# A change to a kernel

A Trainium2 kernel in raw Bass. Each change is traced through the code before it is run; then its result is given, and at the end why.

## The inputs

From the reference program:

~~~python
D_MODEL = 1024
BATCH = 1
SEQ = 256
DEPTH = 2
DEC_BATCH = 1
DEC_SEQ = 64
PAST_LEN = 256
CHUNK = 64
MLA_HEADS = 8
Q_RANK = 256
KV_RANK = 256
NOPE_DIM = 64
ROPE_DIM = 32
V_DIM = 64
ROPE_THETA = 10000.0
Q_BLOCK = 128
ATTN_SCALE = (NOPE_DIM + ROPE_DIM) ** -0.5
MLSTM_HEADS = 4
MLSTM_DH = 128
MLSTM_WIDTH = MLSTM_HEADS * MLSTM_DH
GMLP_GROUPS = 4
GMLP_DG = 128
GMLP_WIDTH = GMLP_GROUPS * GMLP_DG
GMLP_CHUNK = 128
BRANCH_WIDTH = 512
N_BRANCH = 3
N_EXPERTS = 16
N_GROUPS = 4
EXPERTS_PER_GROUP = N_EXPERTS // N_GROUPS
TOP_K = 2
D_EXPERT = 256
D_SHARED = 256
DN_ALPHA = (2 * DEPTH) ** 0.25
DN_BETA = (8 * DEPTH) ** -0.25
EPS = 1e-5
IN_SIZES = (Q_RANK, KV_RANK, ROPE_DIM, MLSTM_WIDTH, MLSTM_WIDTH, MLSTM_WIDTH,
            MLSTM_HEADS, MLSTM_HEADS, MLSTM_WIDTH, GMLP_WIDTH, GMLP_WIDTH, N_BRANCH * D_MODEL)
D_IN = sum(IN_SIZES)
FGATE_OFF = sum(IN_SIZES[:7])
kernel_name = 'streaming_hybrid_mla_mlstm_gmlp_moe'
~~~

The reference program's inputs, by name, type and shape:

~~~text
x_prompt: float32 [1, 256, 1024]
x_sample: float32 [1, 64, 1024]
cache_mla_ckv: float32 [2, 1, 256, 256]
cache_mla_krope: float32 [2, 1, 256, 32]
state_mlstm_c: float32 [2, 1, 4, 128, 128]
state_mlstm_n: float32 [2, 1, 4, 128]
state_mlstm_m: float32 [2, 1, 4]
w_in: float32 [2, 1024, 6696]
b_in: float32 [2, 6696]
q_norm_g: float32 [2, 256]
kv_norm_g: float32 [2, 256]
w_uq: float32 [2, 256, 768]
w_ukv: float32 [2, 256, 1024]
gmlp_ln_g: float32 [2, 512]
gmlp_ln_b: float32 [2, 512]
gmlp_ws: float32 [2, 4, 128, 128]
gmlp_bs: float32 [2, 4, 128]
w_branch: float32 [2, 3, 512, 1024]
w_out: float32 [2, 1024, 1024]
ln1_g: float32 [2, 1024]
ln1_b: float32 [2, 1024]
router_w: float32 [1024, 16]
router_b: float32 [16]
moe_w_gate: float32 [2, 16, 1024, 256]
moe_w_up: float32 [2, 16, 1024, 256]
moe_w_down: float32 [2, 16, 256, 1024]
shared_w_gate: float32 [2, 1024, 256]
shared_w_up: float32 [2, 1024, 256]
shared_w_down: float32 [2, 256, 1024]
ln2_g: float32 [2, 1024]
ln2_b: float32 [2, 1024]
~~~

## The kernel

This version passes the check below. Parts that the changes do not touch are left out, as marked.

~~~python
from contextlib import ExitStack
import concourse.bass as bass
import numpy as np
from concourse import mybir
F32, F16 = mybir.dt.float32, mybir.dt.float16
ALU = mybir.AluOpType
ACT = mybir.ActivationFunctionType
AXX = mybir.AxisListType.X
P = 128
DM, L = 1024, 2
TP, TS, PAST = 256, 64, 256
T = TP + TS
KD = DM // P
HEADS, NOPE, ROPE, VD, RANK = 8, 64, 32, 64, 256
MH, DH, CH = 4, 128, 64
NCH = T // CH
GW = 512
EXPERTS, GROUPS, PER_GROUP, DE = 16, 4, 4, 256
ALPHA = (2 * L) ** 0.25
EPS = 1e-5
ATT_SCALE = (NOPE + ROPE) ** -0.5
KSCALE = DH ** -0.5
NEG = -1e30
MROW = NOPE + ROPE
KATT = MROW + 2
KEYS = PAST + T
KH = KEYS // 2
WS = 64.0
XS = 4.0
UN = 1.0 / (WS * XS)
# ... lines 31 to 35 left out
CAP = 112
# ... lines 37 to 39 left out
RAW = 8
BLK = 8 * P
FRONT = 9
M0, MPER = FRONT, 8
A0, NATT = M0 + MH * MPER, 16
# ... lines 45 to 58 left out
    def __init__(self, ctx, nc, name, per, before=0):
        self.sem, self.per, self.before = ctx.enter_context(nc.semaphore(name)), per, before
    def value(self, layer, n):
        return layer * self.per + (n + self.before)
def build_trunk(nc, d):
    with ExitStack() as ctx:
        def sb(name, shape, dt=F32):
            return ctx.enter_context(nc.sbuf_tensor(name, shape, dt))
        def sig(name, per, before=0):
            return Signal(ctx, nc, name, per, before)
        w32 = sb("w32", [P, RAW, BLK])
        whi = sb("whi", [P, SLOTS, BLK], F16)
        wlo = sb("wlo", [P, SLOTS, BLK], F16)
        xT = sb("xT", [P, KD * T])
# ... lines 73 to 75 left out
        acc = sb("acc", [P, KD * T])
# ... lines 77 to 99 left out
        gvt = arena_b[:, 12 * T:12 * T + 3 * GW].rearrange("p (i n) -> p i n", i=3)
# ... lines 101 to 108 left out
        rows = sb("rows", [P, 4 * GW])
        ws_t = sb("ws_t", [P, 4 * P])
        c_init = sb("c_init", [P, MH * (DH + 1)])
        m_init = sb("m_init", [MH, L])
        rw = sb("rw", [P, KD, EXPERTS])
        rw_hi = sb("rw_hi", [P, KD, EXPERTS], F16)
        rw_lo = sb("rw_lo", [P, KD, EXPERTS], F16)
        rb = sb("rb", [P, 3, EXPERTS])
        cosT = sb("cosT", [P, T])
        sinT = sb("sinT", [P, T])
        ident = sb("ident", [P, P])
# ... lines 120 to 122 left out
        mmask = sb("mmask", [P, T])
        scan_keep = sb("scan_keep", [MH, T])
        bs_bc = sb("bs_bc", [P, 4 * P])
        mats16 = sb("mats16", [P, 3, P], F16)
        slot_no = sb("slot_no", [P, CAP])
        exp_sel = sb("exp_sel", [P, EXPERTS * P], F16)
        rank4 = sb("rank4", [P, 3, GROUPS])
        rank16 = sb("rank16", [P, 3, EXPERTS])
        acc3 = acc[:, :].rearrange("p (n t) -> p n t", t=T)
# ... lines 132 to 140 left out
        kr_t = front3[0:ROPE, 18:20, :]
        kr = sb("kr", [MROW, KEYS])[NOPE:MROW, :]
# ... lines 143 to 161 left out
        cache = c_st[:, :, :].rearrange("p c n -> p (c n)")[:, 0:2 * PAST]
# ... lines 163 to 168 left out
        k_att = [a[:, 0:4 * KEYS].rearrange("p (n t) -> p n t", t=KEYS) for a in (acc, arena_c)]
# ... lines 170 to 180 left out
        rp = sb("rp", [P, 3 * GROUPS, 6])
        rg = sb("rg", [P, 8, 3, GROUPS])
        gate_hi, gate_lo = (f16_a[:, OT0 + GROUPS * (T + n * CAP):][:, 0:GROUPS * CAP] for n in range(2))
        gate32 = hout[0:EXPERTS, :]
        gt_hi = sb("gt_hi", [P, 3, EXPERTS], F16)
        gt_lo = sb("gt_lo", [P, 3, EXPERTS], F16)
        gm16 = sb("gm16", [P, 3, GROUPS], F16)
        place = sb("place", [P, 3, GROUPS])
        most = sb("most", [P, 1])
        most_i = sb("most_i", [P, 1], mybir.dt.int32)
        ht, h1, h2 = mq, mk, mo
# ... lines 192 to 197 stand in the diff
        stored = sig("stored", 16 * 4, 1)
        c_stored = sig("c_stored", 32 * MH, 1)
        consts_set = sig("consts_set", 0)
        ws_masked = sig("ws_masked", 1)
        layer_in = sig("layer_in", 16 * 5)
        rows_fr = sig("rows_fr", 16)
        hi_done = sig("hi_done", NB)
        lo_done = sig("lo_done", NB)
        blk_done = sig("blk_done", NB)
        x_hi = sig("x_hi", 2 * KD, KD)
        x_split = sig("x_split", 2 * KD, KD)
# ... lines 209 to 266 left out
        m_lo = sig("m_lo", KD)
        acc_pre = sig("acc_pre", 2)
# ... lines 269 to 273 left out
        ln_mean = sig("ln_mean", 2)
        ln_ps = sig("ln_ps", 2)
        ln_musq = sig("ln_musq", 2)
# ... lines 277 to 279 left out
        rw_h = sig("rw_h", 1)
# ... lines 281 to 299 left out
        yg_hi = sig("yg_hi", 2 * GROUPS)
        yg_lo = sig("yg_lo", 2 * GROUPS, 2)
        e_silu = sig("e_silu", EXPERTS)
        e_free = sig("e_free", EXPERTS, 2)
        e_prod = sig("e_prod", EXPERTS, 2)
        e_hi = sig("e_hi", EXPERTS)
        e_lo = sig("e_lo", EXPERTS)
        sums = sig("sums", 8)
        gb_ps = sig("gb_ps", EXPERTS)
        u_tanh = sig("u_tanh", 2 * (EXPERTS + 1))
        u_free = sig("u_free", 2 * (EXPERTS + 1))
# ... lines 311 to 317 stand in the diff
            return bank[4 + c if c < 3 else (O0 + c) % 4]
        def gate_index(a):
            return a - 2 if a < 4 else a - 4
        def item_bank(i):
            return bank[(A0 + i) % 4]
        def item_done(l, hf, n):
            if n == 3:
                return blk_done.sem, blk_done.value(l, A0 + 4 * hf + 1)
            if n == QKV - 1:
                return blk_done.sem, blk_done.value(l, A0 + 4 * hf + 2)
            return qkv_ps.sem, qkv_ps.value(l, hf * 9 + (n + 1 if n < 3 else n))
# ... lines 329 to 340 left out
            return z_ev.sem, z_ev.value(l, i + 12)
        block = ctx.enter_context(nc.Block())
        @block.sync
        def _(sp):
            H = KD // 2 * T
            def load(n):
                sp.dma_start(w32[:, n % RAW, :], d["w"][n * P:(n + 1) * P, :]
                             ).then_inc(loaded[n % RAW].sem, 16)
            load(0)
            sp.dma_start(xT[:, 0:H], d["x"][:, 0:H]).then_inc(x_in.sem, 16)
            sp.dma_start(xT[:, H:KD * T], d["x"][:, H:KD * T]).then_inc(x_in2.sem, 16)
# ... lines 352 to 367 stand in the diff
                             kv_out[:, :, :].rearrange("p k t -> p (k t)")).then_inc(stored.sem, 16)
                sp.wait_ge(kr_done.sem, kr_done.value(l, 1))
                sp.dma_start(d["kr_out"][bass.ds(l * ROPE, ROPE), :], kr[:, PAST:KEYS]
                             ).then_inc(stored.sem, 16)
                sp.wait_ge(r_arg.sem, r_arg.value(l, 1))
                sp.dma_start(d["m_out"][bass.ds(l * MH, MH), :], m_at[:, :]).then_inc(stored.sem, 16)
            def key_rows(l):
                sp.wait_ge(c_lo.sem, c_lo.value(l, 3))
                sp.dma_start(k_att[0][NOPE:MROW, :, :], kr.unsqueeze(1).broadcast_to([ROPE, 4, KEYS])
                             ).then_inc(rows_0.sem, 16)
                sp.dma_start(k_att[0][MROW:KATT, :, :],
                             d["att_mask"][:, T:T + KEYS].unsqueeze(1).broadcast_to([2, 4, KEYS])
                             ).then_inc(rows_0.sem, 16)
            def query_rows(l):
                sp.wait_ge(num_ps.sem, num_ps.value(l, MH))
                sp.dma_start(q_att[MROW:KATT, :, :, :].rearrange("p h n t -> p (h n) t"),
                             d["att_mask"][:, 0:T].unsqueeze(1).broadcast_to([2, 8, T])
                             ).then_inc(rows_0.sem, 16)
            def key_rows_1(l):
                sp.wait_ge(sp_ps.sem, sp_ps.value(l, MH))
                sp.wait_ge(g_done.sem, g_done.value(l, MH))
                sp.dma_start(k_att[1][NOPE:MROW, :, :], kr.unsqueeze(1).broadcast_to([ROPE, 4, KEYS])
                             ).then_inc(rows_1.sem, 16)
                sp.dma_start(k_att[1][MROW:KATT, :, :],
                             d["att_mask"][:, T:T + KEYS].unsqueeze(1).broadcast_to([2, 4, KEYS])
                             ).then_inc(rows_1.sem, 16)
            def layer_load(l):
                sp.wait_ge(vg_done.sem, vg_done.value(l - 1, MH))
                sp.dma_start(rows[:, :], d["rows"][bass.ds(l, 1), :].broadcast_to([P, 4 * GW])
                             ).then_inc(rows_fr.sem, 16)
                sp.wait_ge(sp_ps.sem, sp_ps.value(l - 1, MH))
                sp.dma_start(ws_t[:, :], d["ws_t"][bass.ds(l * P, P), :]).then_inc(layer_in.sem, 16)
                sp.wait_ge(g_done.sem, g_done.value(l - 1, MH))
                sp.dma_start(bs_bc[:, :], d["bs_row"][bass.ds(l, 1), :].broadcast_to([P, 4 * P])
                             ).then_inc(layer_in.sem, 16)
                sp.wait_ge(st_done.sem, st_done.value(l - 1, MH))
                sp.dma_start(c_init[:, :], d["c_init"][bass.ds(l * P, P), :]).then_inc(layer_in.sem, 16)
                sp.wait_ge(rows_1.sem, rows_1.value(l - 1, 16 * 2))
                sp.dma_start(kr[:, 0:PAST], d["krope"][bass.ds(l * ROPE, ROPE), :]
                             ).then_inc(layer_in.sem, 16)
                sp.wait_ge(num_ps.sem, num_ps.value(l - 1, MH))
                sp.wait_ge(c_stored.sem, c_stored.value(l - 1, 32 * MH))
                sp.dma_start(cache, d["cache"][bass.ds(l * P, P), :]).then_inc(layer_in.sem, 16)
            for n in range(SLOTS, L * NB):
# ... lines 412 to 417 stand in the diff
                    front_out(n // NB)
                if n % NB == M0 + RAW + 9:
                    key_rows(n // NB)
                if n % NB == A0 + RAW + 1:
                    query_rows(n // NB)
                if n % NB == A0 + RAW + 2:
                    key_rows_1(n // NB)
            for c in range(2, KD + 1, 2):
                sp.wait_ge(x_hi.sem, x_hi.value(L, c - KD))
                sp.dma_start(d["y"][:, (c - 2) * T:c * T], xT[:, (c - 2) * T:c * T]
                             ).then_inc(stored.sem, 16)
            sp.wait_ge(stored.sem, stored.value(L, 16 * 4))
            sp.wait_ge(c_stored.sem, c_stored.value(L, 0))
        @block.gpsimd
        def _(pool):
# ... lines 433 to 438 left out
            for first in (num_ps, att_done, dc_ps, h_done, g_done, s_ps, sp_ps, o_lo, t_sb, stored, c_stored,
# ... lines 440 to 443 left out
        def _(act):
            A = nc.scalar.activation
            def hi_at(l, n):
                n += l * NB
                if n < L * NB:
                    act.wait_ge(loaded[n % RAW].sem, 16 * (n // RAW + 1))
                    if n >= SLOTS:
                        act.wait_ge(blk_done.sem, n + 1 - SLOTS)
                    A(whi[:, n % SLOTS, :], w32[:, n % RAW, :], ACT.Copy, scale=WS
                      ).then_inc(hi_done.sem, 1)
            def ln_scalar(l, k, bias, between=None):
                act.wait_ge(ln_mean.sem, ln_mean.value(l, k + 1))
                A(mu[:, 1, :], bank[MEAN_BANK][:, 0:T], ACT.Square).then_inc(ln_musq.sem, 1)
# ... lines 457 to 462 left out
                for c in range(KD):
                    act.wait_ge(ln_t.sem, ln_t.value(l, KD * k + c + 1))
                    if l == L - 1 and k == 1:
                        A(xT[:, c * T:(c + 1) * T], xT[:, c * T:(c + 1) * T], ACT.Identity,
                          bias=par_c[:, bias + c:bias + c + 1]).then_inc(x_hi.sem, 1)
                    else:
                        A(xhi[:, c, :], xT[:, c * T:(c + 1) * T], ACT.Identity,
                          bias=par_x[:, bias + c:bias + c + 1]).then_inc(x_hi.sem, 1)
            def square(l, k, c):
# ... lines 472 to 474 left out
                A(ysq[:, c % 4, :], acc[:, c * T:(c + 1) * T], ACT.Square).then_inc(y_sq.sem, 1)
            hi_at(0, 0)
            act.wait_ge(x_in.sem, 16)
            for c in range(KD):
                if c == KD // 2:
                    act.wait_ge(x_in2.sem, 16)
                A(xhi[:, c, :], xT[:, c * T:(c + 1) * T], ACT.Copy, scale=XS).then_inc(x_hi.sem, 1)
            for n in range(1, LEAD + 1):
                hi_at(0, n)
            act.wait_ge(consts_set.sem, N_SET)
            act.wait_ge(par_in.sem, 16)
            for l in range(0, L):
                def hi_lead(g):
# ... lines 488 to 502 stand in the diff
                    act.wait_ge(prev_set.sem, prev_set.value(l - 1, 1))
                A(par_c[:, :], layer_par, ACT.Copy)
                A(par_h[:, :], layer_par, ACT.Copy, scale=0.5)
                A(par_a[:, :], layer_par, ACT.Copy, scale=ALPHA)
                A(par_x[:, :], layer_par, ACT.Copy, scale=XS).then_inc(pars.sem, 1)
                act.wait_ge(pars.sem, pars.value(l, 1))
                for g in range(5):
                    hi_lead(g + 1)
                    if g == 2:
                        A(x_tail[:, :, 0:TS], xhi[:, :, TP:T], ACT.Copy)
                        A(x_tail[:, :, TS:P], xlo[:, :, TP:T], ACT.Copy).then_inc(tail_set.sem, 1)
# ... lines 514 to 527 left out
                for i in range(4):
# ... lines 529 to 544 left out
                    if i == 2:
                        act.wait_ge(rows_out.sem, rows_out.value(l, 16))
                        act.dma_start(arena_b[:, 0:3 * MH * T],
                                      d["head_rows"].broadcast_to([P, 3 * MH * T])
# ... lines 549 to 557 left out
                def latents_hi():
                        act.wait_ge(layer_in.sem, layer_in.value(l, 80))
                        A(kv_hi[:, :, 0:PAST], cache.rearrange("p (k t) -> p k t", k=2), ACT.Copy,
# ... lines 561 to 565 left out
                        A(kv_hi[:, 0, PAST:KEYS], znorm[:, 2, :], ACT.Copy,
                          scale=par_x[:, C_KVG:C_KVG + 1])
                        A(kv_hi[:, 1, PAST:KEYS], znorm[:, 3, :], ACT.Copy,
                          scale=par_x[:, C_KVG + 1:C_KVG + 2]).then_inc(c_hi.sem, 1)
                def latents_out():
                        act.wait_ge(stored.sem, stored.value(l, 0))
# ... lines 572 to 575 left out
                for h in range(0, MH):
                    g0 = h * MPER + M0
                    def evac(step, dst, func, par_t, col, scale=UN):
                        act.wait_ge(blk_done.sem, blk_done.value(l, g0 + (step + 1)))
                        A(dst, bank[(M0 + step) % 4][:, 0:T], func, scale=scale,
# ... lines 581 to 626 left out
                act.dma_start(d["gv_out"][bass.ds(l * TS, TS), :], gvt[0:TS, 2, :]).then_inc(stored.sem, 16)
# ... lines 628 to 700 left out
                hi_a(14)
                gate_tanh(14)
                probs_out(UNITS - 1)
                hi_a(15)
                gate_tanh(15)
                out_hi(3)
                for k in range(0, 3):
                    for j in range(4):
                        hi_at(l, k * 4 + (B0 + j + LEAD))
                for c in range(KD):
                    act.wait_ge(m_used.sem, m_used.value(l, 17 + c))
# ... lines 712 to 727 stand in the diff
                act.preload_act_table_set(LN_EXP)
                square(l, 0, KD - 1)
                ln_scalar(l, 0, C_L1B, lambda: hi_lead(U0))
                act.preload_act_table_set(EXP_TANH)
                UPB = [(U0 + j) % 4 for j in range(4)]
                UE = 2 * (EXPERTS + 1)
                def x_tokens(j):
                    for n in range(3 * j, 3 * j + 3):
                        act.wait_ge(xt_ps.sem, xt_ps.value(l, n + 1))
                        A(x_tok[:, n * 512:(n + 1) * 512], bank[4 + n % 3][:, :], ACT.Copy
                          ).then_inc(xt_ev.sem, 1)
# ... lines 739 to 754 left out
                def acc_start(c):
                    a = A(acc[:, c * T:(c + 1) * T], xT[:, c * T:(c + 1) * T], ACT.Identity,
                          scale=ALPHA / XS, bias=par_a[:, C_L1B + c:C_L1B + c + 1])
                    if c == KD - 1:
                        a.then_inc(acc_pre.sem, 1)
# ... lines 760 to 888 left out
        def _(dve):
            V = nc.vector
            def lo_at(l, n):
                n += l * NB
                if n < L * NB:
                    dve.wait_ge(hi_done.sem, n + 1)
                    V.scalar_tensor_tensor(wlo[:, n % SLOTS, :], w32[:, n % RAW, :], WS,
                                           whi[:, n % SLOTS, :], ALU.mult, ALU.subtract
                                           ).then_inc(lo_done.sem, 1)
            def ln_vector(l, k, gain, bias, between=None):
                last = l == L - 1 and k == 1
                par_g = par_c if last else par_x
                def centred(c):
                    V.tensor_tensor(acc[:, c * T:(c + 1) * T], acc[:, c * T:(c + 1) * T],
                                    bank[MEAN_BANK][:, 0:T], ALU.subtract)
                def scaled(c):
                    V.scalar_tensor_tensor(xT[:, c * T:(c + 1) * T], acc[:, c * T:(c + 1) * T],
                                           par_g[:, gain + c:gain + c + 1], ln_r[:, :], ALU.mult, ALU.mult
                                           ).then_inc(ln_t.sem, 1)
                def split(c):
                    dve.wait_ge(x_hi.sem, x_hi.value(l, KD * k + c + 1))
# ... lines 910 to 924 stand in the diff
                    if c in (2, 5):
                        dve.drain()
                    scaled(c)
                    if c + 3 < KD:
                        centred(c + 3)
                if not last:
                    for c in range(KD):
                        split(c)
            def residual(l, k, c, b):
                V.scalar_tensor_tensor(acc[:, c * T:(c + 1) * T], b[:, 0:T], UN,
                                       acc[:, c * T:(c + 1) * T], ALU.mult, ALU.add
                                       ).then_inc(y_done.sem, 1)
                late = k == 1 and c > 3
                if late and c > 4 or not late and c:
                    n = c - 1 if late else c
                    if n <= SUMMED[k]:
                        dve.drain()
                        a = V.tensor_tensor(var[:, 0, :], acc[:, 0:T] if n == 1 else var[:, 0, :],
# ... lines 943 to 949 stand in the diff
                if k == 1 and c in (2, 3):
                    add_square(l, k, c - 1)
                if k == 1 and c == 3:
                    add_square(l, k, c)
                if k == 1 and c == KD - 2:
                    add_square(l, k, 4)
                if k == 1 and c == KD - 1:
                    add_square(l, k, 5)
                    add_square(l, k, 6)
            def add_square(l, k, c):
                dve.wait_ge(y_sq.sem, y_sq.value(l, KD * k + c + 1))
                dve.drain()
                V.tensor_tensor(var[:, 1, :], ysq[:, 0, :] if c == 1 else var[:, 1, :], ysq[:, c % 4, :],
                                ALU.add).then_inc(sq_sum.sem, 1)
            lo_at(0, 0)
            for c in range(KD):
                dve.wait_ge(x_hi.sem, c + 1)
                V.scalar_tensor_tensor(xlo[:, c, :], xT[:, c * T:(c + 1) * T], XS, xhi[:, c, :],
# ... lines 968 to 971 left out
            for l in range(0, L):
# ... lines 973 to 983 left out
                dve.wait_ge(consts_in.sem, 16 * N_CONST)
                dve.wait_ge(stored.sem, stored.value(l, 0))
                V.tensor_scalar(scan_drop, scan_keep[:, :], -1.0, -NEG, ALU.add, ALU.mult)
                V.tensor_copy(m_at[:, 5:6], m_init[:, bass.ds(l, 1)])
# ... lines 988 to 991 left out
                V.tensor_tensor_scan(r_b, scan_keep[:, :], r_f[:, 0, :], 0.0, ALU.mult, ALU.add)
# ... lines 993 to 1004 left out
                m_p = m_at[:, 0:4].unsqueeze(2).broadcast_to([MH, 4, CH])
                rm_p = r_m[:, 0:TP].rearrange("p (c t) -> p c t", t=CH)
                V.tensor_tensor(rm_p, rm_p, m_p, ALU.max)
                V.tensor_scalar(r_m[:, TP:T], r_m[:, TP:T], m_at[:, 5:6], None, ALU.max)
                dve.drain()
                V.tensor_scalar(r_x[:, 0, :], r_m, -1.0, None, ALU.mult)
                dve.drain()
                def chunks(ap):
                    return ap.rearrange("p (c t) -> p c t", t=CH)
                V.tensor_tensor(chunks(r_x[:, 1, 0:TP]), chunks(r_x[:, 0, 0:TP]), m_p, ALU.add)
                V.tensor_scalar(r_x[:, 1, TP:T], r_x[:, 0, TP:T], m_at[:, 5:6], None, ALU.add)
                V.tensor_tensor(r_x[:, 2, :], r_x[:, 0, :], r_b, ALU.subtract)
                V.tensor_tensor(chunks(r_x[:, 3, :]), chunks(r_a),
# ... lines 1018 to 1023 stand in the diff
                dve.drain()
                V.tensor_tensor(kr[:, PAST:KEYS], kr_t[:, 0, :], kr_t[:, 1, :], ALU.add
                                ).then_inc(kr_done.sem, 1)
                def tok_out(b, dst2, dst1, row, last):
                    V.scalar_tensor_tensor(dst2, bank[b][:, 0:2 * P].rearrange("p (i n) -> p i n", i=2),
                                           UN, row.unsqueeze(1).broadcast_to([P, 2, P]), ALU.mult,
                                           ALU.add)
                    V.scalar_tensor_tensor(dst1, bank[b][TS:P, 2 * P:3 * P], UN, row[TS:P, :],
                                           ALU.mult, ALU.add)
                    dve.drain()
                    V.scalar_tensor_tensor(dst1, bank[b][0:TS, 2 * P:3 * P], UN, dst1,
                                           ALU.mult, ALU.add).then_inc(last.sem, 1)
                dve.wait_ge(rows_fr.sem, rows_fr.value(l, 16))
                for i in range(4):
                    if i < 3:
                        lo_lead(6 + i)
                    if i == 1:
                        for k in range(2):
                            dve.wait_ge(rms_std.sem, rms_std.value(l, k + 1))
                            V.tensor_tensor(znorm[:, 2 * k:2 * k + 2, :], zf[:, 1 + 2 * k:3 + 2 * k, :],
                                            rstd[:, k:k + 1, :].broadcast_to([P, 2, T]), ALU.mult
                                            ).then_inc(z_norm.sem, 1)
                    dve.wait_ge(blk_done.sem, blk_done.value(l, 6 + i))
                    tok_out((5 + i) % 4, gvt[:, 0:2, i * P:(i + 1) * P],
                            gvt[0:TS, 2, i * P:(i + 1) * P],
                            rows[:, i * P:(i + 1) * P], tokv)
# ... lines 1050 to 1058 left out
                V.tensor_tensor(rows_m, rows_m, mmask[:, :].unsqueeze(1).broadcast_to([P, MH, T]), ALU.add
# ... lines 1060 to 1062 left out
                def latents_lo():
                        dve.wait_ge(c_hi.sem, c_hi.value(l, 1))
                        V.scalar_tensor_tensor(kv_lo[:, :, 0:PAST], cache.rearrange("p (k t) -> p k t", k=2),
                                               XS, kv_hi[:, :, 0:PAST], ALU.mult, ALU.subtract
                                               ).then_inc(c_lo.sem, 1)
                        ws3 = ws_t[:, :].rearrange("p (n t) -> p n t", t=P)
                        V.tensor_tensor(ws3, ws3, mats16[:, 1:2, :].broadcast_to([P, 4, P]), ALU.mult
# ... lines 1070 to 1076 left out
                        V.scalar_tensor_tensor(kv_lo[:, 0, PAST:KEYS], znorm[:, 2, :],
                                               par_x[:, C_KVG:C_KVG + 1], kv_hi[:, 0, PAST:KEYS], ALU.mult,
                                               ALU.subtract)
                        V.scalar_tensor_tensor(kv_lo[:, 1, PAST:KEYS], znorm[:, 3, :],
                                               par_x[:, C_KVG + 1:C_KVG + 2], kv_hi[:, 1, PAST:KEYS], ALU.mult,
                                               ALU.subtract).then_inc(c_lo.sem, 1)
                for h in range(0, MH):
                    g0 = h * MPER + M0
# ... lines 1085 to 1100 left out
                    tok_out((M0 + 2) % 4, v_tok[:, 0:2, :], v_tok[0:TS, 2, :],
                            rows[:, bass.ds(h * P + GW, P)], tokv)
# ... lines 1103 to 1124 left out
                    V.tensor_copy(c_st[:, 4, :], c_init[:, bass.ds(h * W1, W1)])
# ... lines 1126 to 1151 left out
                    for i, (t0, n) in enumerate(TILES):
                        V.scalar_tensor_tensor(vg[0:n, i, :], gvt[0:n, i, bass.ds(h * P, P)],
                                               stat[0:n, i, 0:1], rows[0:n, bass.ds(h * P + 2 * GW, P)],
                                               ALU.subtract, ALU.mult)
                    dve.drain()
                    for i, (t0, n) in enumerate(TILES):
                        V.scalar_tensor_tensor(vg[0:n, i, :], vg[0:n, i, :], stat[0:n, i, 3:4],
                                               rows[0:n, bass.ds(h * P + 3 * GW, P)], ALU.mult, ALU.add)
# ... lines 1160 to 1178 left out
                    bs_h = bs_bc[:, bass.ds(h * P, P)]
                    V.tensor_tensor(gout[:, 0:TP].rearrange("p (n t) -> p n t", t=P),
                                    bank[6][:, 0:TP].rearrange("p (n t) -> p n t", t=P),
                                    bs_h.unsqueeze(1).broadcast_to([P, 2, P]), ALU.add)
# ... lines 1183 to 1196 left out
                def rotate(hf):
                    for n, (dst, tab) in enumerate(((rot_c, cosT), (rot_s, sinT))):
                        dve.wait_ge(*item_done(l, hf, n))
                        V.scalar_tensor_tensor(dst[:, :], item_bank(ITEM0[hf] + n)[:, 0:T], UN,
                                               tab[:, :], ALU.mult, ALU.mult).then_inc(rot_ev.sem, 1)
                def rotated(hf):
                    dve.drain()
                    for j in range(4):
                        rs = slice(ROPE * j, ROPE * (j + 1))
# ... lines 1206 to 1208 left out
                def v_out(hf):
                    if hf:
                        dve.wait_ge(c_stored.sem, c_stored.value(l, 32 * MH))
                        dve.wait_ge(stored.sem, stored.value(l, 16 * 4))
# ... lines 1213 to 1268 left out
                for n, k in enumerate(BRANCHES):
                    for j in range(4):
# ... lines 1271 to 1273 left out
                        for i in range(2):
                            c = 2 * j + i
                            if n == 0:
                                V.scalar_tensor_tensor(acc[:, c * T:(c + 1) * T],
# ... lines 1278 to 1282 left out
                                                   gates[:, bass.ds((k * 8 + c) * T, T)], 1.0,
                                                   item_bank(34 + c)[:, 0:T], ALU.add, ALU.mult)
                            dve.drain()
                            V.tensor_tensor(acc[:, c * T:(c + 1) * T], acc[:, c * T:(c + 1) * T],
                                            mtmp[c % 2][:, :], ALU.add).then_inc(m_used.sem, 1)
                for c in range(KD):
                    dve.wait_ge(m_hi.sem, m_hi.value(l, c + 1))
                    V.scalar_tensor_tensor(mlo[:, c, :], acc[:, c * T:(c + 1) * T], UN * XS / 2,
                                           mhi[:, c, :], ALU.mult, ALU.subtract).then_inc(m_lo.sem, 1)
                lo_lead(O0)
                V.memset(gate_hi, 0.0)
                V.memset(gate_lo, 0.0)
# ... lines 1295 to 1302 stand in the diff
                        lo_lead(O0 + c + 1)
                ln_vector(l, 0, C_L1G, C_L1B, lambda: lo_lead(U0))
                UPB = [(U0 + j) % 4 for j in range(4)]
                UE = 2 * (EXPERTS + 1)
                dve.wait_ge(r_e.sem, r_e.value(l, 1))
                S, SB, SM, EQ, KY, O1, O2 = range(1, 8)
                V.tensor_scalar(rt[:, S], rt[:, 0], 1.0, None, ALU.add)
                dve.drain()
                V.reciprocal(rt[:, S], rt[:, S])
                dve.drain()
                V.tensor_tensor(rt[:, SB], rt[:, S], rb[:, :, :], ALU.add)
                dve.drain()
# ... lines 1315 to 1324 left out
                V.tensor_tensor(g3(2), g3(0), rg[:, 1, :, 0:1].broadcast_to([P, 3, GROUPS]), ALU.is_equal)
                dve.drain()
                V.tensor_tensor(g3(3), g3(2), rank4[:, :, :], ALU.mult)
# ... lines 1328 to 1330 left out
                V.tensor_tensor(g3(4), g3(3), rg[:, 1, :, 1:2].broadcast_to([P, 3, GROUPS]), ALU.is_equal)
# ... lines 1332 to 1336 left out
                V.tensor_tensor(rt[:, SM].rearrange("p i (g q) -> p (i g) q", q=PER_GROUP), v4,
                                g3(5).rearrange("p i g -> p (i g)").unsqueeze(2).broadcast_to(
# ... lines 1339 to 1345 left out
                for g in range(GROUPS):
                    a = V.tensor_tensor(
                        one_hot[:, g * 3 * CAP:(g + 1) * 3 * CAP].rearrange("p (i n) -> p i n", i=3),
                        slot_no[:, :].unsqueeze(1).broadcast_to([P, 3, CAP]),
                        place[:, :, g:g + 1].broadcast_to([P, 3, CAP]), ALU.is_equal)
                a.then_inc(oh_set.sem, 1)
                V.tensor_copy(most_i[:, :], most[:, :]).then_inc(most_set.sem, 1)
                for n, o in enumerate((O1, O2)):
# ... lines 1354 to 1356 left out
                    V.tensor_tensor(rt[:, EQ], rt[:, SM],
                                    rg[:, 6, :, n:n + 1].broadcast_to([P, 3, EXPERTS]), ALU.is_equal)
                    dve.drain()
                    V.tensor_tensor(rt[:, KY], rt[:, EQ], rank16[:, :, :], ALU.mult)
# ... lines 1361 to 1363 left out
                    V.tensor_tensor(rt[:, o], rt[:, KY],
                                    rg[:, 6, :, 2 + n:3 + n].broadcast_to([P, 3, EXPERTS]), ALU.is_equal)
# ... lines 1366 to 1378 left out
                V.tensor_tensor(rt[:, O2], rt[:, O1], rg[:, 7, :, 1:2].broadcast_to([P, 3, EXPERTS]),
# ... lines 1380 to 1419 left out
                def half_out(hf):
                    dve.wait_ge(acc_pre.sem, acc_pre.value(l, 2))
# ... lines 1422 to 1425 left out
                with dve.If(fits):
# ... lines 1427 to 1435 left out
                    for ee in range(0, EXPERTS // 2):
                        for e2 in range(2):
# ... lines 1438 to 1453 left out
                            V.tensor_tensor(two(h2[:, 0:W2]), two(h1[:, 0:W2]),
                                            bank[4 + 2 * e2][:, 0:CAP].unsqueeze(1).broadcast_to(
# ... lines 1456 to 1513 left out
        def _(pe):
# ... lines 1515 to 1546 left out
            def unread(b, n):
                for _ in range(n):
                    M(bank[b][:, 0:T], mats16[:, 0, :], exp_sel[:, 0:T], start=True, stop=True)
            def stats(l, k):
                pe.wait_ge(y_sum.sem, y_sum.value(l, k + 1))
                M(bank[MEAN_BANK][:, 0:T], ones_dm[:, :], var[:, 0, :], start=True, stop=False)
                for c in range(SUMMED[k] + 1, KD):
                    pe.wait_ge(y_done.sem, y_done.value(l, KD * k + c + 1))
                    a = M(bank[MEAN_BANK][:, 0:T], ones_dm[:, :], acc[:, c * T:(c + 1) * T], start=False,
                          stop=(c == KD - 1))
                a.then_inc(ln_mean.sem, 1)
# ... lines 1558 to 1581 left out
            for l in range(0, L):
# ... lines 1583 to 1620 left out
                for h in range(0, MH):
                    g0 = h * MPER + M0
                    def zb(step, freed_z, freed_v=None):
# ... lines 1624 to 1626 left out
                        return (l, g0 + step, slot(l, g0 + step), (M0 + step) % 4)
                    z_block(*zb(0, 3, 1))
                    z_block(*zb(1, 4, 2))
                    if h == 0:
                        pe.wait_ge(consts_in.sem, 16 * N_CONST)
                        pe.wait_ge(r_exp.sem, r_exp.value(l, 1))
                        for j, src in enumerate((r_a, r_x[:, 3, :])):
                            for i, (t0, m) in enumerate(TILES):
                                c0 = (3 * j + i) * MH
                                a = TR(bank[7][0:m, c0:c0 + MH], src[:, t0:t0 + m], ident[0:MH, 0:MH])
# ... lines 1637 to 1641 left out
                    for i, (t0, n) in enumerate(TILES):
                        a = TR(bank[4][0:n, i * P:(i + 1) * P], mk[:, t0:t0 + n], ident[:, :])
# ... lines 1644 to 1674 left out
                    for i, (t0, n) in enumerate(TILES):
                        off = h * P
                        a = M(bank[6][:, t0:t0 + n], vg[0:n, i, :], ws_t[0:n, bass.ds(off, n)],
# ... lines 1678 to 1717 left out
                def scores(u):
# ... lines 1719 to 1731 left out
                    if r < 2:
                        hh = 2 * p + r
                        for q in range(2):
                            a = M(b[:, P * q:P * q + P * (q + 1)],
                                  q_att[0:KATT, hf, hh, P * q:P * (q + 1)],
                                  k_att[hf][0:KATT, hh, PAST:PAST + P * (q + 1)], start=True, stop=True)
                    else:
                        for r_ in range(2):
                            hh = 2 * p + r_
                            for o, k0, n in ((0, 0, PAST), (PAST, PAST + TP, TS)):
# ... lines 1742 to 1744 left out
                def transposes(u):
# ... lines 1746 to 1748 left out
                    for i in range(3):
                        n = P if u % 3 < 2 or i < 2 else TS
                        a = TR(bank[6][0:n, i * P:(i + 1) * P], prob[:, u % 2, i * P:i * P + n],
                               ident[:, :])
# ... lines 1753 to 1799 left out
                for n, k in enumerate(BRANCHES):
                    pe.wait_ge(bc_lo.sem, bc_lo.value(l, 2 * MH))
                    if k == 0:
                        pe.wait_ge(o_lo.sem, o_lo.value(l, 4))
                    for j in range(4):
                        ready(l, n * 4 + (B0 + j))
                        for i in range(2):
                            c = 2 * j + i
                            if n == 0 and c < 4:
                                pe.wait_ge(*item_freed(l, 30 + c))
                            pe.wait_ge(m_used.sem, m_used.value(l, n * 8 + (c - 3)))
                            a = group(item_bank(34 + c)[:, 0:T], range(4 * i, 4 * i + 4), slot(l, B0 + j),
# ... lines 1812 to 1817 stand in the diff
                    for c in range(3):
                        for w in (whi, wlo):
                            M(out_bank(c)[:, 0:T], w[:, slot(l, O0 + c), k * P:(k + 1) * P],
                              mhi[:, k, :], start=(k == 0 and w is whi), stop=False)
                for c in range(3):
                    for k in range(KD):
                        if c == 0:
                            pe.wait_ge(m_lo.sem, m_lo.value(l, k + 1))
                        a = M(out_bank(c)[:, 0:T], whi[:, slot(l, O0 + c), k * P:(k + 1) * P],
                              mlo[:, k, :], start=False, stop=(k == KD - 1))
                    a.then_inc(blk_done.sem, 1)
                for c in range(3, KD):
# ... lines 1830 to 1840 left out
                EYE, LE, ONE = (mats16[:, n, :] for n in range(3))
                pe.wait_ge(rw_l.sem, rw_l.value(l, 1))
                ready(l, U0 + 2)
                def router(k, passes):
                    for i in range(3):
                        t0 = min(i * P, T - P)
                        for x, w in passes:
                            a = M(bank[(4, 5, 7)[i]][:, i * EXPERTS:(i + 1) * EXPERTS], x[:, k, t0:t0 + P],
                                  w[:, k, :], start=(k == 0 and x is xhi and w is rw_hi),
# ... lines 1850 to 1852 left out
                for k in range(KD):
                    pe.wait_ge(x_hi.sem, x_hi.value(l, k + 1))
                    hi_passes(places, k)
                    router(k, ((xhi, rw_hi), (xhi, rw_lo)))
                for k in range(KD):
                    pe.wait_ge(x_split.sem, x_split.value(l, k + 1))
                    a = router(k, ((xlo, rw_hi),))
# ... lines 1860 to 1889 left out
                def gate_rows(out, e, col, W):
                    M(out, exp_sel[:, bass.ds(e * P, P)], gate_hi[:, bass.ds(col, W)], start=True,
                      stop=False)
                    M(out, exp_sel[:, bass.ds(e * P, P)], gate_lo[:, bass.ds(col, W)], start=False,
# ... lines 1894 to 1923 left out
                with pe.If(fits):
# ... lines 1925 to 1931 left out
                    for gg in range(0, GROUPS // 2):
                        for g2 in range(2):
# ... lines 1934 to 1936 left out
                            for i in range(3):
                                t0, n = TILES[i]
                                a = M(bank[7][0:CAP, t0:t0 + n],
                                      one_hot[:, bass.ds(g * (3 * CAP) + i * CAP, CAP)],
                                      mats16[:, 0, P - n:P], start=True, stop=True)
# ... lines 1942 to 2019 left out
                with pe.Else():
# ... lines 2021 to 2024 left out
                    for i in range(3):
                        a = TR(bank[6][0:EXPERTS, i * P:(i + 1) * P], rt[:, 7, i, :], ident[:, :])
# ... lines 2027 to 2056 left out
def _blocks(inp):
# ... lines 2058 to 2060 left out
    half = ROPE // 2
    swap = np.r_[half:ROPE, 0:half]
    zin = np.cumsum([0, RANK, RANK, ROPE, 512, 512, 512, MH, MH, 512, 512, 512])
    cq, ckv, kr, q, k, v, gi, gf, go, gu, gv, gt = (int(n) for n in zin)
    def cols(i):
# ... lines 2066 to 2068 left out
        gate[2 * ROPE:3 * ROPE] = kr + np.arange(ROPE)
        gate[3 * ROPE:P] = kr + swap
# ... lines 2071 to 2077 left out
    for h in range(MH):
        for n, c in enumerate(heads[h] + gts[3 * h:3 * h + 3]):
            z[M0 + MPER * h + n] = c
# ... lines 2081 to 2083 left out
    for l in range(L):
# ... lines 2085 to 2100 left out
        uq = inp["w_uq"][l].reshape(RANK, HEADS, NOPE + ROPE)
# ... lines 2102 to 2123 left out
    rows = np.stack([inp["b_in"][:, gv:gv + 512], inp["b_in"][:, v:v + 512],
                     inp["gmlp_ln_g"], inp["gmlp_ln_b"]], 1)
    return out.reshape(L * NB * P, BLK), par.reshape(P, L * NPAR), rows.reshape(L, 4 * GW)
def _constants():
    half = ROPE // 2
    pos = np.r_[0:TP, PAST:PAST + TS].astype(np.float32)
    inv = (np.float32(10000.0) ** (-np.arange(half, dtype=np.float32) / half)).astype(np.float32)
    ang = pos[None, :] * inv[:, None]
    cos, sin = np.cos(ang), np.sin(ang)
    s, t = np.arange(P)[:, None], np.arange(T)[None, :]
    tt = t % P
    mmask = np.where((s <= tt) & (s // CH == tt // CH), 0, NEG)
    keep = np.broadcast_to(np.arange(T) % CH != 0, (MH, T))
    att = np.zeros((2, T + KEYS))
    for n in range(2):
        att[n, n * P:n * P + CH] = 1
        att[n, T + PAST + n * P + CH:T + PAST + (n + 1) * P] = NEG
    sel = np.zeros((P, EXPERTS, P), np.float16)
    sel[np.arange(EXPERTS), np.arange(EXPERTS)] = 1
    c = dict(
        cos=np.tile(np.concatenate([cos, cos]), (4, 1)), sin=np.tile(np.concatenate([-sin, sin]), (4, 1)),
        ident=np.eye(P), mmask=mmask, scan_keep=keep,
        att_mask=att,
        rank4=np.broadcast_to(np.arange(GROUPS, 0, -1), (P, 3, GROUPS)),
        rank16=np.broadcast_to(np.arange(EXPERTS, 0, -1), (P, 3, EXPERTS)))
    c["slot_no"] = np.broadcast_to(np.arange(1, CAP + 1), (P, CAP))
    c = {n: np.ascontiguousarray(a, dtype=np.float32) for n, a in c.items()}
    c["mats16"] = np.stack([np.eye(P), np.triu(np.ones((P, P))), np.ones((P, P))], 1).astype(np.float16)
    c["exp_sel"] = sel.reshape(P, EXPERTS * P)
    return c
_OUTS = dict(y=(P, KD * T), ckv=(L * P, 2 * T), kr_out=(L * ROPE, T), m_out=(L * MH, 8),
             gv_out=(L * TS, GW), c_prompt=(L * MH * P, DH + 1), c_sample=(L * MH * P, DH + 1))
def kernel(**inputs):
# ... lines 2157 to 2159 left out
    w, par, rows = _blocks(inp)
# ... lines 2161 to 2163 left out
    arrays = dict(
        x=x.T.reshape(KD, P, T).transpose(1, 0, 2).reshape(P, KD * T), w=w, par=par, rows=rows,
        rb=np.tile(inp["router_b"], 3), rw=inp["router_w"].reshape(KD, P, EXPERTS).transpose(1, 0, 2),
        m_init=inp["state_mlstm_m"][:, 0].T, c_init=c0.transpose(0, 2, 1, 3).reshape(L * P, -1),
        cache=inp["cache_mla_ckv"][:, 0].reshape(L, PAST, 2, P).transpose(0, 3, 2, 1).reshape(L * P, -1),
        krope=inp["cache_mla_krope"][:, 0].transpose(0, 2, 1).reshape(L * ROPE, PAST),
        ws_t=inp["gmlp_ws"].transpose(0, 3, 1, 2).reshape(L * P, -1),
        bs_row=inp["gmlp_bs"].reshape(L, -1), **_constants())
# ... lines 2172 to 2182 left out
    kr = o["kr_out"].reshape(L, ROPE, T).transpose(0, 2, 1).reshape(L, 1, T, ROPE)
# ... lines 2184 to 2186 left out
    return (c(y[None, :TP]), c(y[None, TP:]), c(ckv[:, :, :TP]), c(kr[:, :, :TP]),
            c(cp[..., :DH].swapaxes(3, 4)), c(cp[..., DH]), c(m[..., 4]),
            c(ckv[:, :, TP:]), c(kr[:, :, TP:]), c(cs[..., :DH].swapaxes(3, 4)), c(cs[..., DH]),
            c(m[..., 6]), c(o["gv_out"].reshape(L, 1, TS, GW)))
~~~

## The check

Each version is built for the chip and then run in the instruction-level simulator with its race detector on. The run must end, and the outputs must be finite and agree with the reference within bounds. A version can fail by a data race, a semaphore race, a deadlock, NaN or inf, wrong values, a read of memory that it has not written, or a refusal by the build. The simulator fills memory that was never written with NaN and refuses most reads of bytes that still belong to an earlier tile.

## Change 1, to the kernel above

~~~diff
--- before.py
+++ after.py
@@ -192,6 +192,8 @@
         bank = [ctx.enter_context(nc.psum_tensor(f"bank{i}", [P, 512], F32)) for i in range(8)]
         loaded = [sig(f"loaded{s}", 0) for s in range(RAW)]
         consts_in = sig("consts_in", 0)
+        tables_in = sig("tables_in", 0)
+        router_in = sig("router_in", 0)
         x_in = sig("x_in", 0)
         x_in2 = sig("x_in2", 0)
         par_in = sig("par_in", 0)
@@ -311,7 +313,7 @@
         u_prod = sig("u_prod", 2 * (EXPERTS + 1))
         u_hi = sig("u_hi", 2 * (EXPERTS + 1))
         u_lo = sig("u_lo", 2 * (EXPERTS + 1))
-        N_CONST = 13
+        N_CONST = 4
         SUMMED = (KD - 2, KD - 3)
         MEAN_BANK, SQ_BANK = 6, (5, 7)
         def out_bank(c):
@@ -352,16 +354,25 @@
             for n in range(1, SLOTS):
                 load(n)
             sp.dma_start(par[:, :], d["par"]).then_inc(par_in.sem, 16)
-            for dst, name in ((ident[:, :], "ident"), (mmask[:, :], "mmask"),
-                              (scan_keep[:, :], "scan_keep"), (mats16[:, :, :], "mats16"),
-                              (slot_no[:, :], "slot_no"),
-                              (m_init[:, :], "m_init"),
-                              (cosT[:, :], "cos"), (sinT[:, :], "sin"),
-                              (rw[:, :, :], "rw"), (exp_sel[:, :], "exp_sel"),
-                              (rank4[:, :, :], "rank4"), (rank16[:, :, :], "rank16")):
+            for dst, name in ((ident[:, :], "ident"), (scan_keep[:, :], "scan_keep"), (m_init[:, :], "m_init"),
+                              (mats16[:, :, :], "mats16")):
                 sp.dma_start(dst, d[name]).then_inc(consts_in.sem, 16)
-            sp.dma_start(rb[:, :, :].rearrange("p a e -> p (a e)"),
-                         d["rb"].partition_broadcast(P)).then_inc(consts_in.sem, 16)
+            def front_load():
+                for dst, name in ((mmask[:, :], "mmask"), (cosT[:, :], "cos"), (sinT[:, :], "sin")):
+                    sp.dma_start(dst, d[name]).then_inc(tables_in.sem, 16)
+                sp.dma_start(rows[:, :], d["rows"][0:1, :].broadcast_to([P, 4 * GW])).then_inc(rows_fr.sem, 16)
+            def head_load():
+                for dst, src in ((cache, d["cache"][0:P, :]), (kr[:, 0:PAST], d["krope"][0:ROPE, :]),
+                                 (ws_t[:, :], d["ws_t"][0:P, :]),
+                                 (bs_bc[:, :], d["bs_row"][0:1, :].broadcast_to([P, 4 * P])),
+                                 (c_init[:, :], d["c_init"][0:P, :])):
+                    sp.dma_start(dst, src).then_inc(layer_in.sem, 16)
+            def router_load():
+                for dst, name in ((rw[:, :, :], "rw"), (exp_sel[:, :], "exp_sel"), (slot_no[:, :], "slot_no"),
+                                  (rank4[:, :, :], "rank4"), (rank16[:, :, :], "rank16")):
+                    sp.dma_start(dst, d[name]).then_inc(router_in.sem, 16)
+                sp.dma_start(rb[:, :, :].rearrange("p a e -> p (a e)"),
+                             d["rb"].partition_broadcast(P)).then_inc(router_in.sem, 16)
             def front_out(l):
                 sp.wait_ge(kv_set.sem, kv_set.value(l, 1))
                 sp.dma_start(d["ckv"][bass.ds(l * P, P), :],
@@ -412,6 +423,12 @@
                 if n >= RAW:
                     sp.wait_ge(lo_done.sem, n - RAW + 1)
                 load(n)
+                if n == RAW:
+                    front_load()
+                if n == RAW + 2:
+                    head_load()
+                if n == M0 + RAW:
+                    router_load()
                 if n % NB == U0 and n < NB * (L - 1):
                     layer_load(n // NB + 1)
                 if n % NB == M0 + RAW + 6:
@@ -488,15 +505,6 @@
                     hi_at(l, g + LEAD)
                 act.preload_act_table_set(LN_EXP)
                 act.wait_ge(x_split.sem, x_split.value(l, 0))
-                if l == 0:
-                    act.dma_start(rows[:, :], d["rows"][0:1, :].broadcast_to([P, 4 * GW])
-                                  ).then_inc(rows_fr.sem, 16)
-                for dst, src in () if l else ((cache, d["cache"][bass.ds(l * P, P), :]),
-                                 (kr[:, 0:PAST], d["krope"][bass.ds(l * ROPE, ROPE), :]),
-                                 (ws_t[:, :], d["ws_t"][bass.ds(l * P, P), :]),
-                                 (bs_bc[:, :], d["bs_row"][bass.ds(l, 1), :].broadcast_to([P, 4 * P])),
-                                 (c_init[:, :], d["c_init"][bass.ds(l * P, P), :])):
-                    act.dma_start(dst, src).then_inc(layer_in.sem, 16)
                 layer_par = par[:, bass.ds(l * NPAR, NPAR)]
                 if l:
                     A(par_p[:, :], par_a[:, C_L2B:C_L2B + KD], ACT.Copy).then_inc(prev_set.sem, 1)
@@ -712,16 +720,17 @@
                     A(mhi[:, c, :], acc[:, c * T:(c + 1) * T], ACT.Copy, scale=UN * XS / 2
                       ).then_inc(m_hi.sem, 1)
                 hi_lead(O0)
-                act.wait_ge(m_lo.sem, m_lo.value(l, KD))
-                if l:
-                    for c in range(KD):
+                act.wait_ge(stored.sem, stored.value(l, 16 * 4))
+                act.wait_ge(router_in.sem, 16 * 6)
+                A(rw_hi[:, :, :], rw[:, :, :], ACT.Copy, scale=WS).then_inc(rw_h.sem, 1)
+                for c in range(KD):
+                    act.wait_ge(m_lo.sem, m_lo.value(l, c + 1))
+                    if l:
                         a = A(acc[:, c * T:(c + 1) * T], xT[:, c * T:(c + 1) * T], ACT.Identity,
                               scale=ALPHA / XS, bias=par_p[:, c:c + 1])
-                    a.then_inc(acc_pre.sem, 1)
-                else:
-                    A(acc[:, :], xT[:, :], ACT.Copy, scale=ALPHA).then_inc(acc_pre.sem, 1)
-                act.wait_ge(stored.sem, stored.value(l, 16 * 4))
-                A(rw_hi[:, :, :], rw[:, :, :], ACT.Copy, scale=WS).then_inc(rw_h.sem, 1)
+                    else:
+                        a = A(acc[:, c * T:(c + 1) * T], xT[:, c * T:(c + 1) * T], ACT.Copy, scale=ALPHA)
+                a.then_inc(acc_pre.sem, 1)
                 for c in range(KD - 1):
                     hi_lead(O0 + c + 1)
                     square(l, 0, c)
@@ -910,15 +919,18 @@
                     V.scalar_tensor_tensor(xlo[:, c, :], xT[:, c * T:(c + 1) * T],
                                            par_x[:, bias + c:bias + c + 1], xhi[:, c, :],
                                            ALU.add, ALU.subtract).then_inc(x_split.sem, 1)
-                dve.wait_ge(ln_musq.sem, ln_musq.value(l, k + 1))
-                for c in range(2):
+                dve.wait_ge(ln_mean.sem, ln_mean.value(l, k + 1))
+                for c in range(2 - k):
                     centred(c)
                 dve.wait_ge(ln_ps.sem, ln_ps.value(l, k + 1))
+                dve.wait_ge(ln_musq.sem, ln_musq.value(l, k + 1))
                 V.tensor_tensor(var[:, 0, :], bank[SQ_BANK[k]][:, 0:T], mu[:, 1, :], ALU.subtract)
                 dve.drain()
                 V.tensor_scalar(var[:, 0, :], var[:, 0, :], 0.0, None, ALU.max).then_inc(ln_var.sem, 1)
                 if between is not None:
                     between()
+                for c in range(2 - k, 2):
+                    centred(c)
                 centred(2)
                 dve.wait_ge(ln_std.sem, ln_std.value(l, k + 1))
                 for c in range(KD):
@@ -943,7 +955,7 @@
                                             acc[:, n * T:(n + 1) * T], ALU.add)
                         if n == SUMMED[k]:
                             a.then_inc(y_sum.sem, 1)
-                if k == 0 and c > 1:
+                if k == 0 and 1 < c < KD - 1:
                     add_square(l, k, c - 1)
                 if k == 0 and c == KD - 1:
                     add_square(l, k, c)
@@ -1018,6 +1030,7 @@
                                 chunks(r_x[:, 0, :])[:, :, CH - 1:CH].broadcast_to([MH, NCH, CH]),
                                 ALU.add).then_inc(r_arg.sem, 1)
                 lo_lead(5)
+                dve.wait_ge(tables_in.sem, 16 * 3)
                 dve.wait_ge(z_ev.sem, z_ev.value(l, 1))
                 V.tensor_tensor(kr_t[:, 0, :], zf[2 * ROPE:3 * ROPE, 0, :], cosT[2 * ROPE:3 * ROPE, :], ALU.mult)
                 V.tensor_tensor(kr_t[:, 1, :], zf[3 * ROPE:P, 0, :], sinT[3 * ROPE:P, :], ALU.mult)
@@ -1295,8 +1308,11 @@
                 dve.wait_ge(rw_h.sem, rw_h.value(l, 1))
                 V.scalar_tensor_tensor(rw_lo[:, :, :], rw[:, :, :], WS, rw_hi[:, :, :], ALU.mult,
                                        ALU.subtract).then_inc(rw_l.sem, 1)
+                dve.wait_ge(router_in.sem, 16 * 6)
                 dve.wait_ge(acc_pre.sem, acc_pre.value(l, 1))
                 for c in range(KD):
+                    if c == KD - 1:
+                        add_square(l, 0, c - 1)
                     dve.wait_ge(blk_done.sem, blk_done.value(l, O0 + c + 1))
                     residual(l, 0, c, out_bank(c))
                     if c < KD - 1:
@@ -1812,6 +1828,7 @@
                                       lambda part, kt: (br_lo if part else br_hi)[
                                           :, bass.ds((k * 4 + kt) * T, T)])
                         a.then_inc(blk_done.sem, 1)
+                pe.wait_ge(router_in.sem, 16 * 6)
                 ready(l, O0 + 2)
                 for k in range(KD):
                     pe.wait_ge(m_hi.sem, m_hi.value(l, k + 1))
~~~

### Trace

1. Hunks in order.
- New semaphores `tables_in` and `router_in`.
- `N_CONST` 13 to 4.
- SP start: four constants remain on `consts_in`. `front_load`, `head_load` and `router_load` are defined over mmask, cos, sin, rows; cache, kr, ws_t, bs_bc, c_init; rw, exp_sel, slot_no, rank4, rank16, rb.
- SP loop: these are called at n = 8, 10 and 17.
- ACT: its `rows` and layer-0 `layer_in` DMAs are removed.
- ACT before the O blocks: the `stored` wait and `rw_hi` move up, and `acc` is written per chunk after `m_lo`.
- DVE `ln_vector`: `ln_mean` replaces `ln_musq` as the first wait, and centring is split by `2 - k`.
- DVE `residual` and its loop: `add_square(l, 0, 6)` moves ahead of the last residual.
- DVE waits on `tables_in` and `router_in`; PE waits on `router_in`.

2. Counts. `consts_in` gets ident, scan_keep, m_init and mats16: 4 × 16 = 64 = `16 * N_CONST`. `tables_in` gets three, 48 = `16 * 3`. `router_in` gets five plus rb, 96 = `16 * 6`. `layer_in` gets five, 80 = `layer_in.value(0, 80)`. `rows_fr` gets 16. Every wait asks for the full sum, so an intermediate count, which the Trainium skill's DMA page warns about, satisfies none of them.

3. Are the three calls reached? The loop is `for n in range(SLOTS, L * NB)`; the value of SLOTS is left out. Before it, `for n in range(1, SLOTS): load(n)` fills w32 slots `n % RAW` with no wait, and the loop guards with `if n >= RAW`. That guard has a use only for SLOTS of at most 8, so n = 8 is met. The waits are `lo_done` ≥ 1 at n = 8, ≥ 3 at n = 10 and ≥ 10 at n = 17.

4. Can those loads deadlock? `lo_at(0, 0)` gives the first `lo_done` before any table or row is needed, and `lo_lead(5)` stands before the new `tables_in` wait. The blocks for n = 10 are early front blocks, whose high halves ACT issues with no dependence on `layer_in`. The router load at n = 17 needs ten low halves and is wanted only at O0; the front-output DMAs come later, at n = 23. No printed cycle appears.

5. Who reads the moved constants? DVE reads cosT and sinT right after `dve.wait_ge(tables_in.sem, 16 * 3)`, and mmask further on in the same queue. The rows reads follow the `rows_fr` wait. ACT reads rw after `router_in`. DVE reads rw after `rw_h`, so behind ACT's wait. rb, slot_no, rank4 and rank16 follow DVE's own `router_in` wait. `gate_rows` follows the PE wait. `unread` also reads exp_sel, but its calls are left out, so nothing is concluded from it.

6. Head data. `cache` lies in `c_st`; in layer 0 the printed writer of `c_st` is `V.tensor_copy(c_st[:, 4, :], ...)` inside the heads, after the latents. kr columns 0:PAST are disjoint from PAST:KEYS, which DVE writes. The old ACT DMAs also stood behind `consts_set`; the pool's writes are left out, so a clash there cannot be shown. `latents_hi` waits for all 80. Layer 1's loads still stand in `layer_load`, behind layer-0 readers.

7. ACT's `acc` writes. Chunk c is last read by ACT's own mhi and by DVE's mlo for c, which increments `m_lo`; the new wait is `m_lo.value(l, c + 1)`. Writing chunk 0 while DVE reads chunk 7 touches other columns. Only the eighth write raises `acc_pre`, and the ACT queue is FIFO. Layer 0 keeps scale ALPHA on the unscaled x. This closes.

8. The moved `stored` wait. Its 64 increments come from three SP DMAs at n = 23 and ACT's own gv_out, issued earlier. None needs `m_lo`. For rw_hi in layer 1, ACT has passed that layer's `m_used` waits, and PE ran layer 0's router before the groups behind them. This closes.

9. Squares. With KD = 8, residual for c = 2..6 adds squares 1..5; the loop at c = 7 adds 6; residual(7) adds 7. That is seven in unchanged order. Can `add_square(6)` block? It needs ACT's square 6, which follows `hi_lead(O0 + 7)`; DVE's `lo_lead(O0 + 7)` before it already waits on that conversion. Residual 6 has been issued too. Each add drains first, so var[:, 1, :] is not read stale.

10. `ln_vector`. Old order: `dve.wait_ge(ln_musq.sem, ...)`, then centred(0) and centred(1). New order: `dve.wait_ge(ln_mean.sem, ln_mean.value(l, k + 1))`, then centring, with `ln_musq` waited for only before var is formed. The acc data is safe: `ln_mean` follows PE's reads of acc, and DVE waited for `y_sq` of chunks 0 and 1 in its adds. mu is still covered, because the `ln_musq` wait precedes the subtraction that reads `mu[:, 1, :]`. The k = 1 split gives centred(0) early and 1, 2 later; k = 0 gives 0, 1 early and 2 later. Each chunk is still centred once.

11. What about the PSUM bank? ACT does `act.wait_ge(ln_mean.sem, ...)` and then `A(mu[:, 1, :], bank[MEAN_BANK][:, 0:T], ACT.Square).then_inc(ln_musq.sem, 1)`, reading bank 6, all 128 partitions, 320 columns. DVE's centred(0) reads `bank[MEAN_BANK][:, 0:T]`, the same bank and quadrants. Both are released by one event, PE's `ln_mean` increment, with nothing between them. The removed `ln_musq` wait was what put ACT's read first. The Trainium skill's PSUM page says a ScalarE read and a VectorE read of one bank and quadrant at once raise `PSUM_COLLISION`, and colliding reads mostly return wrong data. ACT's read of 320 columns lasts some hundreds of ns, so the overlap is likely at layer 0, k = 0, and at the other three norms.

12. Could something else order them? `ln_ps` is waited for after centred, so it does not help. `ln_musq` now comes after too. ACT has no wait on DVE between `ln_mean` and its Square. The pair stays unordered. Both are reads, so a detector that needs a writer would not object; the check's terms count a bank conflict as a race.

13. Weighing. The DMA regrouping, the acc chunks and the square order close on printed lines. The one fault left is the unordered pair of reads of bank 6 in `ln_scalar` and `ln_vector`, first met at layer 0's first norm. The forecast is a bank conflict there. The remaining doubt is whether two reads are reported; if not, the values are correct and the version would pass.

Verdict before the run: it fails with a data race (chance of passing: 45 in 100).

### Result

The version failed with a data race.

~~~text
PsumBankConflict: PSUM bank conflict (core 0): Activation READ(bank6) and the earlier DVE READ(bank6) both use PSUM bank 6, partitions 0-31, and nothing orders them: the earlier instruction is DVE instruction #467 and engine Activation is only synchronized with DVE instructions through #464.
Prior Instruction I-5177 : DVE TensorTensor out=[dt.float32@acc_set+320:[[2560, 128], [1, 320]]] in=[dt.float32@acc_set+320:[[2560, 128], [1, 320]], dt.float32@bank6_set:[[512, 128], [1, 320]]] op=AluOpType.subtract 
Current Instruction I-1516 : ACT Activation wait:S[ln_mean]>=1 out=[dt.float32@mu_var_set+320:[[1280, 128], [1, 320]]] in=[dt.float32@bank6_set:[[512, 128], [1, 320]], 0, 1, 0] func=ActivationFunctionType.Square  update:S[ln_musq]++1
~~~

## Trying a fix

Step 11 found it: I-5177 is DVE's `centred` subtraction, I-1516 ACT's Square, both on bank 6 after `ln_mean`. ACT is synchronized only through DVE #464, not #467. DVE must take `ln_musq` before its first centring; the changed first wait is the fault.

~~~diff
--- before.py
+++ after.py
@@ -920,9 +920,8 @@
                                            par_x[:, bias + c:bias + c + 1], xhi[:, c, :],
                                            ALU.add, ALU.subtract).then_inc(x_split.sem, 1)
-                dve.wait_ge(ln_mean.sem, ln_mean.value(l, k + 1))
+                dve.wait_ge(ln_musq.sem, ln_musq.value(l, k + 1))
                 for c in range(2 - k):
                     centred(c)
                 dve.wait_ge(ln_ps.sem, ln_ps.value(l, k + 1))
-                dve.wait_ge(ln_musq.sem, ln_musq.value(l, k + 1))
                 V.tensor_tensor(var[:, 0, :], bank[SQ_BANK[k]][:, 0:T], mu[:, 1, :], ALU.subtract)
                 dve.drain()
~~~

ACT's Square raises `ln_musq` on completion, so every DVE centring now follows that read of bank 6, in both norms of both layers; `mu[:, 1, :]` stays covered. ACT waits on no centring before its Square, so no cycle arises. The split by `2 - k` and the load regrouping stay. The remaining risk is a fault hidden behind the first norm, such as an `exp_sel` read by an `unread` call that is left out; it looks small. Chance of passing: 88 in 100.

The patched version failed with a data race.

~~~text
RaceCondition: Single-core race (core 0)
READ(acc) without proper synchronization with prior op WRITE(acc) which is DVE instruction #724, but this READ is only synchronized with DVE instructions through #722.
Prior Instruction I-5717 : DVE TensorTensor out=[dt.float32@acc_set+320:[[2560, 128], [1, 320]]] in=[dt.float32@acc_set+320:[[2560, 128], [1, 320]], dt.float32@bank6_set:[[512, 128], [1, 320]]] op=AluOpType.subtract 
Current Instruction I-5722 : DVE TensorScalarPtr out=[dt.float32@xT_set+320:[[2560, 128], [1, 320]]] in=[dt.float32@acc_set+320:[[2560, 128], [1, 320]], dt.float32@par_x_set+67:[[82, 128], [1, 1]], dt.float32@q_in_set:[[320, 128], [1, 320]]] op0=AluOpType.mult reverse0=False op1=AluOpType.mult reverse1=False apply_transpose=False is_tensor_scalar_addr=False is_scalar_tensor_tensor=True is_tensor_tensor_scan=False negate_second_output=False  update:S[ln_t]++1
~~~

### A second try, on top of the first

The bank 6 conflict is gone; a fault that it hid now shows, in one queue. The offset +320 is chunk 1: I-5717 is `centred(1)`, I-5722 `scaled(1)`. At k = 1, `range(2 - k)` leaves only `centred(0)` ahead of the `dve.drain()` before the maximum, and the added `range(2 - k, 2)` issues `centred(1)` after it. Then come `centred(2)`, `scaled(0)`, `centred(3)` and `scaled(1)`, but the loop first drains at c = 2. The write is #724; the read is synchronized only through #722, likely the maximum behind `ln_std`. A repair needs a drain before `scaled(1)` at k = 1. Draining at `2 - k` too supplies it and keeps the split; k = 0 stays unchanged, since 2 is already listed.

~~~diff
--- before.py
+++ after.py
@@ -934,5 +934,5 @@
                 dve.wait_ge(ln_std.sem, ln_std.value(l, k + 1))
                 for c in range(KD):
-                    if c in (2, 5):
+                    if c in (2 - k, 2, 5):
                         dve.drain()
                     scaled(c)
~~~

At k = 1 the drains now stand before `scaled(1)`, `scaled(2)` and `scaled(5)`. The first covers chunks 1 to 3, the second chunk 4, the third chunks 5 to 7; chunk 0 is covered by the drain before the maximum. At k = 0 the list is as before. No semaphore count changes and a drain waits on no other engine, so no deadlock is added. What remains is a fault in layer 1 that both races hid. Chance of passing: 90 in 100.

The patched version passed the check.

The runs confirm both halves in the simulator, not on a chip. The two patches together order both pairs. They give up centring without a wait for ACT's Square, which the changed wait allowed, and keep the split by `2 - k`. The added drain is needed only at k = 1. The second try's "A repair needs a drain before `scaled(1)`" is too strict about the means: a wait on a semaphore that `centred(1)` raises would also order the pair, as would a drain straight after `centred(2)`. Which instruction #722 is rests on the left-out `between` argument.

## Why change 1 failed

Two engines that use one PSUM bank and quadrant must be ordered, two reads included; the rule is in step 11's page and in the first message. Before the change, DVE's `ln_musq` wait stood ahead of all centring, so ACT's read had completed. The page measured a ScalarE read against a VectorE read raising `PSUM_COLLISION` with mostly wrong data, so a chip is harmed when the two overlap. Not run on a chip here.

The second rule concerns one engine: queue order alone does not make a DVE read of an earlier DVE write safe. The Trainium skill's Vector engine page measured stale reads between consecutive DVE instructions with no semaphore; one DVE instruction in between removed them in its trials. Here three DVE instructions lie between the write and the read, so harm on a chip is not shown, but the check wants the order. Before the change, `centred(0)` and `centred(1)` both stood ahead of the drain before the maximum, in both norms.

The trace in hindsight. The forecast was right. Steps 10 to 12 decided it: the moved `ln_musq` wait, the two bank 6 reads behind one increment, and no other order between them. Steps 10 and 13 missed one thing. Step 10's "The acc data is safe" looked at PE's reads and at ACT's squares, not at DVE's own write and read once `centred(1)` moves behind the drain. So "The one fault left" in step 13 is false, as the second message shows. Step 13's "the version would pass" is false for the same reason: had the two reads gone unreported, the race on acc would still have failed it. The doubt in step 13, "whether two reads are reported", is settled: the first message reports a READ against a READ. Steps 3 and 6 leaned on left-out lines (the value of SLOTS, the pool's writes), and step 5 left `unread` open, so step 13's "close on printed lines" claims too much for the regrouped DMAs. The regrouped DMAs, the acc chunks and the square order stay in the patched version, which supports those closings in the simulator.

To carry over. When a wait is moved later so that work starts sooner, list every engine released by the earlier semaphore and check that any two of them that touch the same PSUM bank and quadrant are still ordered by something else, reads against reads included. When an instruction is moved past a drain, check that another drain, or a wait that covers its completion, still stands before its first reader, even on the same engine.
